# A change to a kernel

A Trainium2 kernel in Tile for eight cores. Each change is traced through the code before it is run; then its result is given, and at the end why.

## The inputs

From the reference program:

~~~python
D_MODEL = 1024
BATCH = 1
SEQ = 512
DEPTH = 1
CHUNK = 64
PLE_DIM = 256
HEAD_DIM = 64
SWA_HEADS = 8
SWA_KV_HEADS = 2
SWA_GROUP = SWA_HEADS // SWA_KV_HEADS
WINDOW = 128
SWA_BLOCK = WINDOW
FOX_HEADS = 8
FOX_BLOCK = 128
D_FF = 4 * D_MODEL
N_BRANCH = 2
RMS_EPS = 1e-6
SWA_Q = SWA_HEADS * HEAD_DIM
SWA_KV = SWA_KV_HEADS * HEAD_DIM
FOX_W = FOX_HEADS * HEAD_DIM
GATE_W = N_BRANCH * D_MODEL
SPLIT_POINTS = tuple(np.cumsum([SWA_Q, SWA_KV, SWA_KV, FOX_W, FOX_W, FOX_W, FOX_HEADS]).tolist())
D_IN = SPLIT_POINTS[-1] + GATE_W
kernel_name = "hybrid_swa_sink_fox_gated_block"
_drawn_inputs = setup_float32
def setup_float32(seed: int = 0) -> dict:
    key = jax.random.key(0)
    ks = jax.random.split(key, 18)
    def dense(k, fan_in, fan_out):
        return jax.random.normal(k, (DEPTH, fan_in, fan_out), jnp.float32) * fan_in ** -0.5
    def gain(k, shape):
        return 1.0 + 0.02 * jax.random.normal(k, shape, jnp.float32)
    return {
        "x": jax.random.normal(ks[0], (BATCH, SEQ, D_MODEL), jnp.float32),
        "p": jax.random.normal(ks[1], (DEPTH, BATCH, SEQ, PLE_DIM), jnp.float32),
        "g_mix": gain(ks[2], (DEPTH, D_MODEL)),
        "w_in": dense(ks[3], D_MODEL, D_IN),
        "b_forget": 3.0 + 0.5 * jax.random.normal(ks[4], (DEPTH, FOX_HEADS), jnp.float32),
        "swa_sinks": 0.5 * jax.random.normal(ks[5], (DEPTH, SWA_HEADS), jnp.float32),
        "w_br_swa": dense(ks[6], SWA_Q, D_MODEL),
        "w_br_fox": dense(ks[7], FOX_W, D_MODEL),
        "w_mix_out": dense(ks[8], D_MODEL, D_MODEL),
        "g_mlp": gain(ks[9], (DEPTH, D_MODEL)),
        "w_ff1": dense(ks[10], D_MODEL, D_FF),
        "w_ff2": dense(ks[11], D_FF, D_MODEL),
        "g_ple": gain(ks[12], (DEPTH, D_MODEL)),
        "w_ple_gate": dense(ks[13], D_MODEL, D_MODEL),
        "w_ple_proj": dense(ks[14], PLE_DIM, D_MODEL),
        "g_final": gain(ks[15], (D_MODEL,)),
    }
def setup_float32(seed=0):
    import zlib
    import numpy as np
    out = dict(_drawn_inputs(seed))
    spreads = {}
    factors = {'g_mix': 7.913,
     'swa_sinks': 8.0,
     'g_mlp': 9.432,
     'g_ple': 200.0,
     'g_final': 23.847,
     'p': 8.0,
     'w_ple_gate': 8.0,
     'w_ple_proj': 8.0}
    for name, (base, spread) in spreads.items():
        noise = np.random.default_rng([zlib.crc32(name.encode()), seed]).standard_normal(out[name].shape)
        drawn = base * np.exp(spread * noise) if base else spread * noise
        out[name] = __import__('jax').numpy.asarray(drawn.astype(out[name].dtype))
    for name, factor in factors.items():
        out[name] = (out[name] * factor).astype(out[name].dtype)
    return out
def setup_inputs():
    return {k: jnp.asarray(v).astype(jnp.bfloat16) for k, v in setup_float32(0).items()}
~~~

## The kernel

This version passes the check below.

~~~python
import concourse.bass as bass
from concourse import mybir
from concourse.masks import make_identity
BF = mybir.dt.bfloat16
F16 = mybir.dt.float16
F32 = mybir.dt.float32
AF = mybir.ActivationFunctionType
ALU = mybir.AluOpType
AX = mybir.AxisListType
ET = mybir.EngineType
ALL8 = ("core_a", "core_b", "hbm")
GROUPS = [list(range(8))]
EPS = 1e-6
NEG = -1e30
LNEXP = "natural_log_exp_and_others"
SIGM = "sigmoid_and_others"
def input_shard_spec():
    return {
        "p": (None, None, ALL8, None),
        "x": (None, ALL8, None),
        "b_forget": (None, ALL8),
        "swa_sinks": (None, ALL8),
        "w_ff1": (None, None, ALL8),
        "w_ff2": (None, ALL8, None),
    }
def kernel(tc, ins, outs):
    nc = tc.nc
    with (
        tc.sbuf_pool(name="sb", bufs=1) as sb,
        tc.sbuf_pool(name="wk", bufs=3) as wk,
        tc.psum_pool(name="ps", bufs=1) as pp,
        tc.manual_schedule(engines={ET.PE, ET.Activation, ET.DVE, ET.SP}),
    ):
        body(tc, nc, ins, outs[0], sb, wk, pp)
def body(tc, nc, ins, out, sb, wk, pp):
    V, S, G, T, D = nc.vector, nc.scalar, nc.gpsimd, nc.tensor, nc.sync
    def psA(name, dt=F32, shape=(128, 512)):
        return pp.tile(list(shape), dt, name=name, tag="A", bufs=4)
    def psB(name, dt=F32, shape=(128, 512)):
        return pp.tile(list(shape), dt, name=name, tag="B", bufs=2)
    def psC(name, dt=F32, shape=(128, 512)):
        return pp.tile(list(shape), dt, name=name, tag="C", bufs=2)
    def after(later, earlier):
        tc.add_manual_dep(later.ins, earlier.ins.name,
                          mybir.DependencyInfo(mybir.DependencyClass.Sync, mybir.DependencyReason.DATA),
                          reason="order of loads")
        return later
    S.preload_act_table_set(LNEXP)
    xo = sb.tile([64, 1024], BF, name="xo")
    S.dma_start(out=xo[:], in_=ins["x"][0])
    graw = sb.tile([8, 4, 128], BF, name="graw")
    gnames = ("g_mix", "g_mlp", "g_ple", "g_final")
    def load_g(i):
        src = ins[gnames[i]][:] if i == 3 else ins[gnames[i]][0]
        return (S if i == 0 else D).dma_start(out=graw[:, i, :], in_=src.rearrange("(k p) -> k p", p=128))
    load_g(0)
    bfo = sb.tile([128, 1], BF, name="bfo")
    S.dma_start(out=bfo[:], in_=ins["b_forget"][:, :].to_broadcast([128, 1]))
    wbr = sb.tile([128, 8, 1024], BF, name="wbr", tag="big16")
    def load_br(h):
        D.dma_start(out=wbr[0:64, h:h + 2, :], in_=ins["w_br_swa"][0, h * 64:(h + 2) * 64].rearrange("(h d) n -> d h n", d=64))
        D.dma_start(out=wbr[64:128, h:h + 2, :], in_=ins["w_br_fox"][0, h * 64:(h + 2) * 64].rearrange("(h d) n -> d h n", d=64))
    pid = D.partition_id()
    QA, QB, LA, LB, KH, KL, KB = (sb.tile([128, 512], F16, name=nm) for nm in ("QA", "QB", "LA", "LB", "KH", "KL", "KB"))
    sph = sb.tile([128, 4, 128], F16, name="sph")
    vz = sb.tile([128, 4, 3, 64], F16, name="vz")
    sinkc = sb.tile([128, 1], BF, name="sinkc")
    G.memset(sinkc[:], 0.0)
    w_in = ins["w_in"][0].rearrange("(k p) n -> p k n", p=128)
    wq = sb.tile([128, 8, 128], BF, name="wq")
    wkk = sb.tile([128, 8, 128], BF, name="wkk")
    wv = sb.tile([128, 8, 128], BF, name="wv")
    wf = sb.tile([128, 8, 1], BF, name="wf")
    wg = sb.tile([128, 8, 256], BF, name="wg")
    kv = (pid // 4) * 64
    D.dma_start(out=wq[:, :, 0:64], in_=w_in[:, :, bass.ds(pid * 64, 64)])
    D.dma_start(out=wq[:, :, 64:128], in_=w_in[:, :, bass.ds(pid * 64 + 768, 64)])
    D.dma_start(out=wkk[:, :, 0:64], in_=w_in[:, :, bass.ds(kv + 512, 64)])
    D.dma_start(out=wkk[:, :, 64:128], in_=w_in[:, :, bass.ds(pid * 64 + 1280, 64)])
    D.dma_start(out=wf[:], in_=w_in[:, :, bass.ds(pid + 2304, 1)])
    zero = sb.tile([128, 512], BF, name="zero")
    V.memset(zero[:], 0.0)
    slopes = sb.tile([128, 8], F32, name="slopes")
    for h in range(8):
        V.memset(slopes[:, h:h + 1], 2.0 ** (-(h + 1)))
    pid_s = S.partition_id()
    myslope = sb.tile([128, 1], F32, name="myslope")
    S.copy(myslope[:], slopes[:, bass.ds(pid_s, 1)])
    onesb = sb.tile([128, 128], BF, name="onesb")
    V.memset(onesb[:], 1.0)
    eps = sb.tile([128, 1], F32, name="eps")
    V.memset(eps[:], EPS)
    ramp = sb.tile([128, 32], BF, name="ramp")
    V.tensor_tensor_scan(ramp[:], onesb[:, 0:32], zero[:, 0:32], 0.0, op0=ALU.add, op1=ALU.add)
    rampT = sb.tile([128, 32], BF, name="rampT")
    V.transpose(rampT[:], ramp[:])
    idb = sb.tile([128, 128], BF, name="idb")
    V.memset(idb[:], 0.0)
    for i in range(4):
        r = slice(32 * i, 32 * i + 32)
        V.tensor_tensor(idb[r, r], ramp[r, :], rampT[r, :], op=ALU.is_equal)
    def warm(n, w=512):
        t = psB("warm")
        for _ in range(n):
            T.matmul(t[:, 0:w], zero[:, 0:128], zero[:, 0:w], start=True, stop=True)
    warm(4)
    xops = [psA("xops", BF, (128, 4, 64)) for _ in range(2)]
    for k in range(8):
        T.transpose(xops[k // 4][:, k % 4, :], xo[:, k * 128:(k + 1) * 128], idb[0:64, 0:64])
    gps = psC("gps", BF, (128, 4, 8))
    gT = sb.tile([128, 32], F32, name="gT")
    T.transpose(gps[:, 0, :], graw[:, 0, :], idb[0:8, 0:8])
    V.tensor_copy(gT[:, 0:8], gps[:, 0, :])
    def gB(i, k0, k1, w=64):
        return gT[:, 8 * i + k0:8 * i + k1].unsqueeze(2).to_broadcast([128, k1 - k0, w])
    def rstd_tail(sp, nm):
        ln = sb.tile([128, 64], F32, name="ln" + nm)
        S.activation(ln[:], sp[:], AF.Ln, bias=eps[:], scale=1.0 / 1024)
        r = sb.tile([128, 64], F32, name="r" + nm)
        S.activation(r[:], ln[:], AF.Exp, scale=-0.5)
        return r
    def stat_mm(sp, sq, k0, k1):
        for k in range(k0, k1):
            T.matmul(sp[:], onesb[:], sq[:, k, :], start=k == 0, stop=k == 7)
    H = ((0, 4), (4, 8))
    PIECES = ((0, 2), (2, 4), (4, 8))
    def norm_mul(nm, hg, r):
        u = []
        for i, (a, b) in enumerate(PIECES):
            t = sb.tile([128, b - a, 64], F16, name=f"{nm}{i}")
            last = V.tensor_tensor(t[:], hg[:, a:b, :], r[:].unsqueeze(1).to_broadcast([128, b - a, 64]), op=ALU.mult)
            u.append(t)
        return u, last
    def gather_u(u, nm, tag):
        res = []
        for i, (a, b) in enumerate(PIECES):
            t = sb.tile([128, b - a, 8, 64], F16, name=f"{nm}{i}", tag=f"{tag}{i}")
            with tc.collective(replica_groups=GROUPS, shared_outs=[t[:]], sems=1, stream=f"{nm}{i}") as cc:
                (recv,) = cc.sems
                inc = cc.remote_dma_broadcast_einops(t[:], u[i][:], remote_sem=recv, repeat="R p k f -> S p k R f")
                cc.wait_inc(recv, inc, acquire=[t[:]])
            res += [t[:, k] for k in range(b - a)]
        return res
    sq1 = sb.tile([128, 8, 64], BF, name="sq1")
    xg = sb.tile([128, 8, 64], F32, name="xg")
    ssp1 = psC("ssp1", F32, (128, 64))
    for i, (a, b) in enumerate(H):
        S.activation(sq1[:, a:b], xops[i][:], AF.Square)
        V.tensor_tensor(xg[:, a:b], xops[i][:], gB(0, a, b), op=ALU.mult)
        if i == 0:
            warm(1, 128)
        stat_mm(ssp1, sq1, a, b)
    r1 = rstd_tail(ssp1, "1")
    u1, last_u1 = norm_mul("u1", xg, r1)
    warm(5)
    ua = gather_u(u1, "ua", "ug")
    def load_w(t, ap, k0, k1, dep=None):
        r = ap.rearrange("(k p) n -> p k n", p=128)
        i = D.dma_start(out=t[:, k0:k1, :], in_=r[:, k0:k1, :])
        if dep is not None:
            after(i, dep)
    after(D.dma_start(out=wv[:, :, 0:64], in_=w_in[:, :, bass.ds(kv + 640, 64)]), last_u1)
    D.dma_start(out=wv[:, :, 64:128], in_=w_in[:, :, bass.ds(pid * 64 + 1792, 64)])
    D.dma_start(out=sinkc[0:1, :], in_=ins["swa_sinks"][:, :])
    for i in range(2):
        D.dma_start(out=wg[:, i * 4:i * 4 + 4, :], in_=w_in[:, i * 4:i * 4 + 4, bass.ds(pid * 256 + 2312, 256)])
    for i in range(1, 4):
        load_g(i)
    po = sb.tile([64, 256], BF, name="po")
    D.dma_start(out=po[:], in_=ins["p"][0, 0])
    for h in range(0, 8, 2):
        load_br(h)
    wmix = sb.tile([128, 8, 1024], BF, name="wmix")
    for k in range(0, 4):
        load_w(wmix, ins["w_mix_out"][0], k, k + 1)
    tri = sb.tile([128, 512], F16, name="tri")
    G.memset(tri[:], 1.0)
    G.affine_select(out=tri[:], in_=tri[:], compare_op=ALU.is_ge, fill=0.0, base=0,
                    pattern=[[1, 512]], channel_multiplier=-1)
    cmask = sb.tile([128, 128], BF, name="cmask")
    G.memset(cmask[:], 0.0)
    G.affine_select(out=cmask[:], in_=cmask[:], compare_op=ALU.is_ge, fill=NEG, base=0,
                    pattern=[[-1, 128]], channel_multiplier=1)
    dist = sb.tile([128, 256], F32, name="dist")
    G.iota(dist[:], [[-1, 256]], base=128, channel_multiplier=1, allow_small_or_imprecise_dtypes=True)
    idh = sb.tile([128, 128], F16, name="idh")
    V.tensor_copy(idh[:], idb[:])
    dmask = sb.tile([128, 256], BF, name="dmask")
    V.scalar_tensor_tensor(dmask[:], dist[:], -1.0, dist[:], op0=ALU.mult, op1=ALU.min)
    V.memset(dmask[0:64, 192:256], NEG)
    V.memset(dmask[64:128, 0:64], NEG)
    dslope = sb.tile([128, 128], BF, name="dslope")
    V.tensor_scalar(dslope[:], idb[:], myslope[:], None, op0=ALU.mult)
    losel = sb.tile([64, 1], F32, name="losel")
    V.memset(losel[:], 0.0)
    V.memset(losel[0:2, :], -1.0)
    V.memset(losel[0:1, :], 0.0)
    V.memset(sph[:], 0.0)
    G.memset(QA[64:128, :], 0.0)
    G.memset(LA[64:128, :], 0.0)
    G.memset(LB[0:64, :], 0.0)
    G.memset(LB[0:3, :], 1.0)
    G.memset(QB[0:64, :], 0.0)
    G.memset(vz[:, :, 1, :], 0.0)
    qp = psA("qp")
    kp = psA("kp")
    def qk_mm(w, p, k0, k1):
        for k in range(k0, k1):
            T.matmul(p[:], w[:, k, :], ua[k], start=k == 0, stop=k == 7)
    def f_mm():
        for t in range(4):
            for k in range(8):
                T.matmul(fps[:, t:t + 1], ua[k][:, 2 * t:2 * t + 2, :], wf[:, k, :], start=k == 0, stop=k == 7)
    vps = []
    def v_mm(i):
        p = psB("vps", F32, (128, 2, 128))
        for t in range(2):
            for k in range(8):
                T.matmul(p[:, t, :], ua[k][:, 4 * i + 2 * t:4 * i + 2 * t + 2, :], wv[:, k, :], start=k == 0, stop=k == 7)
        vps.append(p)
    A_, B_, ALL = slice(0, 64), slice(64, 128), slice(0, 128)
    def hi_part(hi, p, r, sc=1.0):
        S.activation(hi[r, :], p[r, :], AF.Copy, scale=sc)
    def lo_part(lo, p, hi, r, sc=1.0):
        V.scalar_tensor_tensor(lo[r, :], p[r, :], sc, hi[r, :], op0=ALU.mult, op1=ALU.subtract)
    fps = psC("fps", F32, (128, 4))
    lf, na, sp = (sb.tile([128, 4], F32, name=nm) for nm in ("lf", "na", "sp"))
    def sp_in():
        V.tensor_scalar(lf[:], fps[:], bfo[:], None, op0=ALU.add)
        V.scalar_tensor_tensor(na[:], lf[:], -1.0, lf[:], op0=ALU.mult, op1=ALU.min)
    def sp_act():
        S.activation(na[:], na[:], AF.Exp)
        S.activation(na[:], na[:], AF.Ln, bias=1.0)
    def sp_hi():
        V.scalar_tensor_tensor(sp[:], lf[:], 0.0, na[:], op0=ALU.min, op1=ALU.subtract)
        V.tensor_scalar(sph[:, :, 0:2], sp[:].unsqueeze(2).to_broadcast([128, 4, 2]), -1.0, None, op0=ALU.mult)
        V.scalar_tensor_tensor(sph[:, :, 2], sp[:], -1.0, sph[:, :, 0], op0=ALU.mult, op1=ALU.subtract)
    def v_out(eng, i):
        (S.copy if eng is S else V.tensor_copy)(vz[:, 2 * i:2 * i + 2, 0:3:2, :],
                                                vps[i][:].rearrange("p t (h d) -> p t h d", h=2))
    cps = psC("cps")
    chi = sb.tile([64, 512], F16, name="chi")
    def dec_mm():
        for t in range(4):
            T.matmul(cps[:, t * 128:512], sph[:, t, :], tri[:, 0:512 - t * 128], start=t == 0, stop=t == 3)
    def c_hi():
        S.copy(chi[:], cps[0:64, :])
    def c_lo():
        V.scalar_tensor_tensor(KB[0:64, :], chi[:], losel[:], cps[0:64, :], op0=ALU.mult, op1=ALU.add)
    def kb_copy():
        G.tensor_copy(KB[64:128, :], KH[64:128, :])
    oT = psC("oT")
    oS = sb.tile([128, 512], F16, name="oS")
    gsend = sb.tile([128, 2, 512], F16, name="gsend")
    class Unit:
        def __init__(self, half, n):
            self.half, self.n = half, n
            self.kb0 = (n - 1 if n else 0) if half == 0 else 0
            self.nk = n + 1 - self.kb0
            self.w = self.nk * 128
        def scores(self):
            qs = slice(self.n * 128, (self.n + 1) * 128)
            ks = slice(self.kb0 * 128, (self.n + 1) * 128)
            w = self.w
            s = self.s = psA("s")
            if self.half == 0:
                T.matmul(s[:, 0:w], QA[:, qs], KH[:, ks], start=True, stop=False)
                T.matmul(s[:, 0:w], LA[:, qs], KH[:, ks], start=False, stop=False)
                T.matmul(s[:, 0:w], QA[:, qs], KL[:, ks], start=False, stop=False)
                T.matmul(s[:, 0:w], dslope[:], dmask[:, 256 - w:256], start=False, stop=True)
                T.matmul(s[:, w:w + 1], onesb[:], sinkc[:], start=True, stop=True)
                self.we = w + 1
            else:
                T.matmul(s[:, 0:w], QB[:, qs], KH[:, ks], start=True, stop=False)
                T.matmul(s[:, 0:w], QB[:, qs], KL[:, ks], start=False, stop=False)
                T.matmul(s[:, w - 128:w], idb[:], cmask[:], start=False, stop=False)
                T.matmul(s[:, 0:w], LB[:, qs], KB[:, ks], start=False, stop=True)
                self.we = w
        def rmax(self):
            self.nm = wk.tile([128, 1], F32, name="nm", bufs=6)
            V.tensor_reduce(self.nm[:], self.s[:, 0:self.we], axis=AX.X, op=ALU.max, negate=True)
        def exp(self):
            self.P = wk.tile([128, 513], F16, name="P", bufs=6)
            self.rs = wk.tile([128, 1], F32, name="rs", bufs=6)
            S.activation(self.P[:, 0:self.we], self.s[:, 0:self.we], AF.Exp, bias=self.nm[:], accum_out=self.rs[:])
        def diag(self):
            rc = wk.tile([128, 1], F32, name="rc", bufs=6)
            V.reciprocal(rc[:], self.rs[:])
            self.dr = wk.tile([128, 128], F16, name="dr", bufs=6)
            V.tensor_scalar(self.dr[:], idh[:], rc[:], None, op0=ALU.mult)
        def trans(self):
            self.pt = psB("pt")
            for j in range(self.nk):
                T.matmul(self.pt[:, j * 128:(j + 1) * 128], self.P[:, j * 128:(j + 1) * 128], self.dr[:], start=True, stop=True)
        def evac(self, eng):
            self.PT = wk.tile([128, 512], F16, name="PT", bufs=8)
            (S.copy if eng is S else V.tensor_copy)(self.PT[:, 0:self.w], self.pt[:, 0:self.w])
        def pv(self):
            h, n = self.half, self.n
            for j in range(self.nk):
                T.matmul(oT[:, n * 128:(n + 1) * 128], vz[:, self.kb0 + j, h:h + 2, :],
                         self.PT[:, j * 128:(j + 1) * 128], start=False, stop=False, skip_group_check=True)
    gall = sb.tile([128, 16, 64], F16, name="gall")
    def gate_act(b, gp):
        r = S.activation(gsend[:, b, :], gp[:], AF.Sigmoid)
        dst = gall[:].rearrange("p (r b) f -> p b r f", b=2)[:, b]
        with tc.collective(replica_groups=GROUPS, shared_outs=[gall[:]], sems=1, stream=f"g{b}") as cc:
            (recv,) = cc.sems
            inc = cc.remote_dma_broadcast_einops(dst, gsend[:, b, :], remote_sem=recv, rearrange="R p (S f) -> S p R f")
            cc.wait_inc(recv, inc, acquire=[dst])
        return r
    A = [Unit(0, n) for n in range(4)]
    B = [Unit(1, n) for n in range(4)]
    T.matmul(oT[:], zero[:, 0:128], zero[:], start=True, stop=False, skip_group_check=True)
    gp = [psC("gp0"), None]
    def gate_part(b, k0, k1):
        if gp[b] is None:
            gp[b] = psA("gp1")
        for k in range(k0, k1):
            T.matmul(gp[b][:], wg[:, k, b * 128:(b + 1) * 128], ua[k], start=k == 0, stop=k == 7)
    qk_mm(wkk, kp, 0, 2)
    qk_mm(wq, qp, 0, 2)
    qk_mm(wq, qp, 2, 4)
    qk_mm(wkk, kp, 2, 4)
    f_mm()
    qk_mm(wq, qp, 4, 8)
    sp_in()
    sp_act()
    sp_hi()
    qk_mm(wkk, kp, 4, 8)
    hi_part(QB, qp, B_, 0.125)
    hi_part(QA, qp, A_, 0.125)
    lo_part(LB, qp, QB, B_, 0.125)
    dec_mm()
    hi_part(KH, kp, ALL)
    lo_part(LA, qp, QA, A_, 0.125)
    v_mm(0)
    kb_copy()
    c_hi()
    lo_part(KL, kp, KH, ALL)
    c_lo()
    A[3].scores()
    v_out(V, 0)
    A[2].scores()
    A[3].rmax()
    B[3].scores()
    A[2].rmax()
    A[3].exp()
    A[2].exp()
    A[3].diag()
    B[2].scores()
    B[3].rmax()
    A[3].trans()
    gate_part(0, 0, 2)
    A[2].diag()
    B[3].exp()
    B[2].rmax()
    B[0].scores()
    A[1].scores()
    A[3].evac(S)
    B[3].diag()
    B[2].exp()
    B[0].rmax()
    v_mm(1)
    A[1].rmax()
    B[0].exp()
    B[2].diag()
    A[1].exp()
    B[0].diag()
    B[3].trans()
    v_out(V, 1)
    B[1].scores()
    B[3].evac(S)
    A[1].diag()
    B[0].trans()
    A[3].pv()
    A[0].scores()
    B[1].rmax()
    B[0].evac(S)
    A[1].trans()
    B[2].trans()
    B[1].exp()
    A[0].rmax()
    B[0].pv()
    gate_part(0, 2, 4)
    A[1].evac(V)
    A[0].exp()
    B[2].evac(V)
    A[1].pv()
    A[2].trans()
    B[3].pv()
    B[1].diag()
    A[2].evac(S)
    B[2].pv()
    A[0].diag()
    B[1].trans()
    A[2].pv()
    A[0].trans()
    B[1].evac(V)
    gate_part(0, 4, 6)
    A[0].evac(S)
    B[1].pv()
    V.tensor_copy(oS[:, 128:512], oT[:, 128:512])
    A[0].pv()
    S.preload_act_table_set(SIGM)
    last_o = V.tensor_copy(oS[:, 0:128], oT[:, 0:128])
    oall = sb.tile([128, 8, 64], F16, name="oall")
    with tc.collective(replica_groups=GROUPS, shared_outs=[oall[:]], sems=1, stream="o") as cc:
        (recv,) = cc.sems
        inc = cc.remote_dma_broadcast_einops(oall[:], oS[:], remote_sem=recv, rearrange="R p (S f) -> S p R f")
        cc.wait_inc(recv, inc, acquire=[oall[:]])
    gate_part(0, 6, 8)
    last_g = gate_act(0, gp[0])
    gate_part(1, 0, 2)
    gate_part(1, 2, 4)
    gate_part(1, 4, 6)
    gate_part(1, 6, 8)
    last_g = gate_act(1, gp[1])
    S.preload_act_table_set(LNEXP)
    for k in range(4, 8):
        load_w(wmix, ins["w_mix_out"][0], k, k + 1, {4: last_o, 6: last_g}.get(k))
    w1 = sb.tile([128, 8, 512], BF, name="w1")
    for k in range(0, 8, 2):
        load_w(w1, ins["w_ff1"][0], k, k + 2)
    wproj = sb.tile([128, 2, 1024], BF, name="wproj")
    load_w(wproj, ins["w_ple_proj"][0], 0, 2)
    t1 = sb.tile([128, 8, 64], F16, name="t1")
    t2 = sb.tile([128, 8, 64], F16, name="t2")
    mixed = sb.tile([128, 8, 64], F16, name="mixed")
    for a, b in H:
        ya = psA("ya", F32, (128, 4, 64))
        yb = psA("yb", F32, (128, 4, 64))
        for m in range(a, b):
            ms = slice(m * 128, (m + 1) * 128)
            for h in range(8):
                T.matmul(ya[:, m - a, :], wbr[0:64, h, ms], oall[0:64, h, :], start=h == 0, stop=h == 7)
                T.matmul(yb[:, m - a, :], wbr[64:128, h, ms], oall[64:128, h, :], start=h == 0, stop=h == 7)
        V.tensor_tensor(t1[:, a:b], ya[:], gall[:, a:b, :], op=ALU.mult)
        V.tensor_tensor(t2[:, a:b], yb[:], gall[:, 8 + a:8 + b, :], op=ALU.mult)
        V.tensor_tensor(mixed[:, a:b], t1[:, a:b], t2[:, a:b], op=ALU.add)
    def proj64(p, w, src, k0, k1, m0=0, m1=8):
        for m in range(m0, m1):
            for k in range(k0, k1):
                T.matmul(p[:, m - m0, :], w[:, k, m * 128:(m + 1) * 128], src[:, k, :], start=k == k0, stop=k == k1 - 1)
    mp = []
    for a, b in H:
        p = psB("mp", F32, (128, 4, 64))
        T.matmul(p[:], zero[:, 0:128], zero[:, 0:256], start=True, stop=False, skip_group_check=True)
        for m in range(a, b):
            T.matmul(p[:, m - a, :], xo[:, m * 128:(m + 1) * 128], idb[0:64, 0:64], start=False, stop=False, skip_group_check=True)
        mp.append(p)
    gps = psC("gps2", BF, (128, 3, 8))
    for i in range(3):
        T.transpose(gps[:, i, :], graw[:, 1 + i, :], idb[0:8, 0:8])
    V.tensor_copy(gT[:, 8:32], gps[:])
    pops = psC("pops", BF, (128, 2, 64))
    for k in range(2):
        T.transpose(pops[:, k, :], po[:, k * 128:(k + 1) * 128], idb[0:64, 0:64])
    poT = sb.tile([128, 2, 64], BF, name="poT")
    V.tensor_copy(poT[:], pops[:])
    def mix_mm(i, k0, k1):
        a, b = H[i]
        for m in range(a, b):
            for k in range(k0, k1):
                T.matmul(mp[i][:, m - a, :], wmix[:, k, m * 128:(m + 1) * 128], mixed[:, k, :], start=False, stop=False,
                         skip_group_check=True)
    h1 = sb.tile([128, 8, 64], F32, name="h1")
    hg1 = sb.tile([128, 8, 64], F32, name="hg1")
    sq2 = sb.tile([128, 8, 64], BF, name="sq2")
    ssp2 = psC("ssp2", F32, (128, 64))
    mix_mm(0, 0, 4)
    mix_mm(1, 0, 4)
    mix_mm(0, 4, 8)
    mix_mm(1, 4, 8)
    for i, (a, b) in enumerate(H):
        S.activation(sq2[:, a:b], mp[i][:], AF.Square)
        V.tensor_tensor(hg1[:, a:b], mp[i][:], gB(1, a, b), op=ALU.mult)
        stat_mm(ssp2, sq2, a, b)
    r2 = rstd_tail(ssp2, "2")
    u2, last_u2 = norm_mul("u2", hg1, r2)
    for i, (a, b) in enumerate(H):
        S.copy(h1[:, a:b], mp[i][:])
    ub = gather_u(u2, "ub", "ug")
    w2 = sb.tile([128, 4, 1024], BF, name="w2")
    for k in range(4):
        load_w(w2, ins["w_ff2"][0], k, k + 1, last_u2 if k == 0 else None)
    wple = sb.tile([128, 8, 1024], BF, name="wple")
    for k in range(8):
        load_w(wple, ins["w_ple_gate"][0], k, k + 1)
    pjp = psC("pjp", F32, (128, 8, 64))
    for m in range(8):
        for k in range(2):
            T.matmul(pjp[:, m, :], wproj[:, k, m * 128:(m + 1) * 128], poT[:, k, :], start=k == 0, stop=k == 1)
    pj = sb.tile([128, 8, 64], F32, name="pj")
    S.copy(pj[:], pjp[:])
    warm(2)
    aT = sb.tile([128, 4, 512], F16, name="aT")
    fp = [psA("fp") for _ in range(4)]
    for k0, k1 in ((0, 2), (2, 4)):
        for m in range(4):
            for k in range(k0, k1):
                T.matmul(fp[m][:], w1[:, k, m * 128:(m + 1) * 128], ub[k], start=k == 0, stop=False)
    for m in range(4):
        for k in range(4, 8):
            T.matmul(fp[m][:], w1[:, k, m * 128:(m + 1) * 128], ub[k], start=False, stop=k == 7)
        rl = wk.tile([128, 512], F16, name="rl")
        S.activation(rl[:], fp[m][:], AF.Relu, scale=1.0 / 16)
        V.tensor_tensor(aT[:, m, :], rl[:], rl[:], op=ALU.mult)
    CH = [(0, 2), (2, 4), (4, 6), (6, 7), (7, 8)]
    recvs = []
    h2 = sb.tile([128, 8, 64], F32, name="h2")
    hg2 = sb.tile([128, 8, 64], F32, name="hg2")
    sq3 = sb.tile([128, 8, 64], BF, name="sq3")
    ssp3 = psC("ssp3", F32, (128, 64))
    def ff2_mm(dp, m, k0, k1, t0=0, t1=512):
        for k in range(k0, k1):
            T.matmul(dp[:], w2[:, k, m * 128:(m + 1) * 128], aT[:, k, t0:t1], start=k == 0, stop=k == 3)
    def ff2_chunk(c):
        a, b = CH[c]
        n = b - a
        ds_ = wk.tile([128, n, 512], F16, name=f"ds{n}", bufs=3 if n == 2 else 2)
        if c == 4:
            for i, (f, t0) in enumerate(((V.tensor_copy, 0), (S.copy, 256))):
                dp = psA("dp", F32, (128, 256))
                ff2_mm(dp, a, 0, 4, t0, t0 + 256)
                f(ds_[:, 0, t0:t0 + 256], dp[:])
        elif c == 0:
            dps = [psA("dp") for _ in range(2)]
            for k0, k1 in ((0, 3), (3, 4)):
                for m in range(2):
                    ff2_mm(dps[m], m, k0, k1)
            V.tensor_copy(ds_[:, 0, :], dps[0][:])
            S.copy(ds_[:, 1, :], dps[1][:])
        else:
            for m in range(a, b):
                dp = psA("dp")
                ff2_mm(dp, m, 0, 4)
                if m % 2 or m == 6:
                    S.copy(ds_[:, m - a, :], dp[:])
                else:
                    V.tensor_copy(ds_[:, m - a, :], dp[:])
        dr_ = wk.tile([128, 8, n, 64], F16, name=f"drr{n}", bufs=3 if n == 2 else 2)
        with tc.collective(replica_groups=GROUPS, shared_outs=[dr_[:]], sems=1, stream=f"d{c}") as cc:
            (recv,) = cc.sems
            inc = cc.remote_dma_broadcast_einops(dr_[:], ds_[:], remote_sem=recv, rearrange="R p m (S f) -> S p R m f")
            cc.wait_inc(recv, inc, acquire=[dr_[:]])
        recvs.append(dr_)
    def sum_chunk(c):
        a, b = CH[c]
        sp2 = psB("sp2", F32, (128, b - a, 64))
        for r in range(8):
            T.matmul(sp2[:], idh[:], recvs[c][:, r, :, :], start=r == 0, stop=r == 7)
        V.scalar_tensor_tensor(h2[:, a:b, :], sp2[:], 256.0, h1[:, a:b, :], op0=ALU.mult, op1=ALU.add)
        S.activation(sq3[:, a:b], h2[:, a:b], AF.Square)
    for c in range(5):
        ff2_chunk(c)
    for c in range(4):
        sum_chunk(c)
    V.tensor_tensor(hg2[:, 0:4], h2[:, 0:4], gB(2, 0, 4), op=ALU.mult)
    sum_chunk(4)
    V.tensor_tensor(hg2[:, 4:8], h2[:, 4:8], gB(2, 4, 8), op=ALU.mult)
    stat_mm(ssp3, sq3, 0, 7)
    warm(1)
    stat_mm(ssp3, sq3, 7, 8)
    warm(4)
    r3 = rstd_tail(ssp3, "3")
    S.preload_act_table_set(SIGM)
    u3 = sb.tile([128, 8, 64], F16, name="u3")
    for a, b in H:
        V.tensor_tensor(u3[:, a:b], hg2[:, a:b], r3[:].unsqueeze(1).to_broadcast([128, 4, 64]), op=ALU.mult)
    th3 = sb.tile([128, 8, 64], F32, name="th3")
    ad = sb.tile([128, 8, 64], F32, name="ad")
    h3 = sb.tile([128, 8, 64], F32, name="h3")
    hg3 = sb.tile([128, 8, 64], BF, name="hg3")
    sq4 = sb.tile([128, 8, 64], BF, name="sq4")
    ssp4 = psC("ssp4", F32, (64, 1))
    PARTS = ((0, 3), (3, 6), (6, 8))
    lps = []
    for a, b in PARTS:
        lp = psA("lp", F32, (128, b - a, 64))
        proj64(lp, wple, u3, 0, 8, a, b)
        lps.append(lp)
    ops = [psB("op", BF, (64, 512)) for _ in range(2)]
    for i, (a, b) in enumerate(PARTS):
        S.activation(th3[:, a:b], lps[i][:], AF.Sigmoid)
        if i == 1:
            S.activation(sq4[:, 0:3], h3[:, 0:3], AF.Square)
        V.tensor_tensor(ad[:, a:b], th3[:, a:b], pj[:, a:b], op=ALU.mult)
        V.tensor_tensor(h3[:, a:b], ad[:, a:b], h2[:, a:b], op=ALU.add)
        if i == 1:
            G.tensor_tensor(sq4[:, a:b], h3[:, a:b], h3[:, a:b], op=ALU.mult)
        if i == 2:
            S.preload_act_table_set(LNEXP)
            V.tensor_tensor(sq4[:, a:b], h3[:, a:b], h3[:, a:b], op=ALU.mult)
        (V if i == 2 else G).tensor_tensor(hg3[:, a:b], h3[:, a:b], gB(3, a, b), op=ALU.mult)
    for k in range(8):
        T.matmul(ssp4[:], sq4[:, k, :], onesb[:, 0:1], start=k == 0, stop=k == 7)
        if k == 2:
            warm(1)
    for k in range(8):
        T.transpose(ops[k // 4][:, k % 4 * 128:k % 4 * 128 + 128], hg3[:, k, :], idb[:])
    r4 = sb.tile([64, 1], F32, name="r4")
    ln4 = sb.tile([64, 1], F32, name="ln4")
    S.activation(ln4[:], ssp4[:], AF.Ln, bias=eps[0:64], scale=1.0 / 1024)
    S.activation(r4[:], ln4[:], AF.Exp, scale=-0.5)
    ob = sb.tile([64, 1024], BF, name="ob")
    S.activation(ob[:, 0:512], ops[0][:], AF.Copy, scale=r4[:])
    V.tensor_scalar(ob[:, 512:1024], ops[1][:], r4[:], None, op0=ALU.mult)
    oall2 = sb.tile([64, 8, 1024], BF, name="oall2", tag="big16")
    with tc.collective(replica_groups=GROUPS, shared_outs=[oall2[:]], sems=1, stream="z") as cc:
        (recv,) = cc.sems
        inc = cc.remote_dma_broadcast_einops(oall2[:], ob[:], remote_sem=recv, repeat="R p f -> S p R f")
        cc.wait_inc(recv, inc, acquire=[oall2[:]])
    ov = out[0].rearrange("(r p) f -> p r f", p=64)
    D.dma_start(out=ov[:, 0:4], in_=oall2[:, 0:4])
    S.dma_start(out=ov[:, 4:8], in_=oall2[:, 4:8])
~~~

## The check

Each version is built for the chip and then run in the instruction-level simulator with its race detector on. The run must end, and the outputs must be finite and agree with the reference within bounds. A version can fail by a data race, a semaphore race, a deadlock, NaN or inf, wrong values, a read of memory that it has not written, or a refusal by the build. The simulator fills memory that was never written with NaN and refuses most reads of bytes that still belong to an earlier tile. Tile gives a tile its slot at its first write; tiles of one tag take their slots in the order in which the code first writes them, while other ready work may be reordered; a deadlock over slots is found when the kernel is built.

## Change 1, to the kernel above

~~~diff
--- before.py
+++ after.py
@@ -1,5 +1,6 @@
 import concourse.bass as bass
 from concourse import mybir
+from concourse.libnrt import PhysicalAddress, get_dma_mask_from_physical, logical_to_physical_core_id
 from concourse.masks import make_identity
 BF = mybir.dt.bfloat16
 F16 = mybir.dt.float16
@@ -609,8 +610,16 @@
     oall2 = sb.tile([64, 8, 1024], BF, name="oall2", tag="big16")
     with tc.collective(replica_groups=GROUPS, shared_outs=[oall2[:]], sems=1, stream="z") as cc:
         (recv,) = cc.sems
-        inc = cc.remote_dma_broadcast_einops(oall2[:], ob[:], remote_sem=recv, repeat="R p f -> S p R f")
-        cc.wait_inc(recv, inc, acquire=[oall2[:]])
+        for arm in tc.SwitchCoreId([ET.Pool], n=256):
+            rank = arm.logical % 8
+            def phys(r):
+                return logical_to_physical_core_id(arm.logical - rank + r, arm.node_id_4)
+            to = PhysicalAddress.from_phys(phys(0), node_id=arm.node_id_4)
+            cc.remote_dma(oall2[:, rank, :], ob[:], remote_sem=recv, pid=to.pnc, routing_id=to.rid,
+                          dma_engine_mask=get_dma_mask_from_physical(arm.pa.phys, to.phys))
+            if rank == 0:
+                n = sum(get_dma_mask_from_physical(phys(r), to.phys).bit_count() for r in range(8))
+                cc.wait_inc(recv, n, acquire=[oall2[:]])
     ov = out[0].rearrange("(r p) f -> p r f", p=64)
     D.dma_start(out=ov[:, 0:4], in_=oall2[:, 0:4])
     S.dma_start(out=ov[:, 4:8], in_=oall2[:, 4:8])
~~~

### Trace

1. The diff, in order.
 - Import hunk: adds `PhysicalAddress, get_dma_mask_from_physical, logical_to_physical_core_id`; no memory touched.
 - Send hunk: removes one `remote_dma_broadcast_einops` from `ob` into `oall2` on all ranks, and one `wait_inc(recv, inc, acquire=[oall2[:]])` run on every core.
 - It adds a Pool switch of 256 arms. Each arm has `rank = arm.logical % 8`, a `cc.remote_dma` into `oall2[:, rank, :]` at the core `phys(0)`, and, only if `rank == 0`, a `wait_inc` for `n`.
 - Buffers: `ob` [64,1024] BF, `oall2` [64,8,1024] BF, tag "big16" shared with `wbr`. Semaphore: `recv` of stream "z". The two output DMAs after it are unchanged.

2. Shapes of the new send. `oall2[:, rank, :]` is [64,1024] bf16 and `ob[:]` is [64,1024] bf16, 2048 bytes per partition on each side. For rank 0 the destination is bytes 0..2047 of each row, for rank 3 bytes 6144..8191, for rank 7 bytes 14336..16383. The eight slices are disjoint and cover the 16384 bytes. Row block `r` is then stored through `ov = out[0].rearrange("(r p) f -> p r f", p=64)`, so rank r supplies tokens 64r..64r+63, the same layout as the removed `"R p f -> S p R f"`. The layout matches.

3. Who is addressed? For `arm.logical` = 0, rank 0, `phys(0)` is logical 0. For logical 5, rank 5, `arm.logical - rank + 0` = 0, so logical core 0 again. For logical 13, rank 5, the target is logical 8, the first core of that group of eight. So each group's rank 0 receives all eight blocks, its own included, and ranks 1 to 7 receive none. The removed broadcast filled `S`, every core.

4. Does rank 0's count match? Its wait sums `get_dma_mask_from_physical(phys(r), to.phys).bit_count()` over r = 0..7. Each sender uses `get_dma_mask_from_physical(arm.pa.phys, to.phys)`, with `arm.pa.phys` plausibly equal to its own `phys(rank)`. If each engine in a mask increments `recv` once, the sum is the full total, so the wait cannot pass early on partial arrivals. The body of `cc.remote_dma` is left out, so its increment unit is not settled by the printed lines; the construction is at least consistent.

5. Could the remote writes land on rank 0 while it still reads `wbr`? `oall2` takes the "big16" slot of `wbr` (8 x 1024 x 2 = 16384 bytes per partition). The last reads of `wbr` are the `ya`/`yb` matmuls. The context still declares `shared_outs=[oall2[:]]`, and a collective has ready signals for which its peers wait. That declaration is unchanged, so the receiver's slot remains guarded as far as the printed lines show.

6. Is `ob` complete before the Pool arm sends it? It is written by `S.activation(ob[:, 0:512], ...)` and `V.tensor_scalar(ob[:, 512:1024], ...)`. Tile tracks the source operand of the send and emits the cross-engine waits, and no later instruction writes `ob`. Nothing overwrites the source while it is in flight.

7. What went with the removed wait? On every core it both waited for `recv` and named `oall2` as acquired before the two reads:
 `D.dma_start(out=ov[:, 0:4], in_=oall2[:, 0:4])` and `S.dma_start(out=ov[:, 4:8], in_=oall2[:, 4:8])`.
 On rank 0 the arm waits for `n` and then leaves the switch; SP and Activation can be held behind Pool. On rank 1 the arm issues one send and ends, with no wait. The DMAs stand outside the switch and no condition on the core guards them, so they run there too.

8. What does rank 1 read? Search for writers of its `oall2`: the only lines that write the tile are the eight `cc.remote_dma` calls, and step 3 sends all of them to rank 0. Not even its own `ob` is copied locally. Rank 4 and rank 7 are in the same state. Their `oall2` is therefore read in full, 64 partitions by 16384 bytes, without a write.

9. What do those bytes hold? The slot last held `wbr`, loaded by `load_br(h)` for h = 0, 2, 4, 6 over partitions 0..127 and all eight heads. Partitions 0..63 hold `w_br_swa` rows. So the bytes are finite weights, not NaN, and they still belong to the earlier tile. The simulator refuses such a read.

10. Could it be harmless, if only rank 0's `out` is compared? Even so, the DMA instruction runs on ranks 1 to 7 and reads stale bytes; the refusal concerns the read, not the comparison. Build-time tracking does not help: the acquire traced in the rank 0 arms can make Tile regard the tile as written, so the build may accept it, yet at run time the other arms write nothing.

11. Could a hang come first? Ranks 1 to 7 wait on nothing new, and rank 0 receives from all eight in the collective. Each send is issued before the sender's reads, so a failing read on rank 1 does not need rank 0 to have received its blocks. No cycle appears.

12. Could the builder refuse the switch? The arms use Pool, which can issue DMAs, and both operands lie in SBUF. The helper code for `SwitchCoreId` and a conditional `wait_inc` is left out; no printed rule is broken.

13. Weighing. Rank 0's data path looks sound. On ranks 1 to 7 the read in step 8 has no writer on any schedule, and it precedes any comparison of outputs. If the stale read were not refused, those cores would store weights as output, giving wrong values if they are compared. The forecast is a refused read of `oall2` on a core other than rank 0, where the bytes still hold `wbr`.

Verdict before the run: it reads memory that it has not written, or goes out of bounds (chance of passing: 12 in 100).

### Result

The version read memory that it had not written, or went out of bounds.

~~~text
concourse.bass_interp.WorkerFailure: Worker process crashed during simulation: 2 (exit code 1), 3 (exit code 1), 4 (exit code 1), 5 (exit code 1), 6 (exit code 1), 7 (exit code 1), 8 (exit code 1)
Worker 2 raised RuntimeError: Attempt to read data for sbuf tensor oall2_1276 (id: 158) accessed memory that's potentially conflicting with
- wbr_112 (line 60, id: 9)
(The other workers' errors are in this exception's `raised`, and on stderr.)
~~~

## Why change 1 failed

Another version passed the same check. Against the failing version:

~~~diff
--- before.py
+++ after.py
@@ -621,5 +621,6 @@
                 n = sum(get_dma_mask_from_physical(phys(r), to.phys).bit_count() for r in range(8))
                 cc.wait_inc(recv, n, acquire=[oall2[:]])
     ov = out[0].rearrange("(r p) f -> p r f", p=64)
-    D.dma_start(out=ov[:, 0:4], in_=oall2[:, 0:4])
-    S.dma_start(out=ov[:, 4:8], in_=oall2[:, 4:8])
+    with tc.If(pid == 0):
+        D.dma_start(out=ov[:, 0:4], in_=oall2[:, 0:4])
+        D.dma_start(out=ov[:, 4:8], in_=oall2[:, 4:8])
~~~

Change 1 replaces a broadcast that filled `oall2` on every core with `cc.remote_dma(oall2[:, rank, :], ob[:], ...)` whose target is always `phys(0)`, that is `arm.logical - rank`, the rank 0 core of the group. The eight slices therefore all land on rank 0. On ranks 1 to 7 no line writes `oall2`, yet `D.dma_start(out=ov[:, 0:4], in_=oall2[:, 0:4])` and the matching `S.dma_start` stand outside the switch and run on every core.

`oall2` shares tag "big16" with `wbr` in a pool with `bufs=1`, so on those cores the bytes still hold `wbr`. The read is refused, and the message names exactly `oall2_1276` against `wbr_112`. Seven workers, 2 to 8, crashed, which fits ranks 1 to 7; that worker 1 is rank 0 is likely, not printed.

The repair puts both stores under `tc.If(pid == 0)`, so only the core that receives the blocks reads them. That cures the read. Moving the second store from `S` to `D` accompanies it.

The rule comes from the message: like most reads of bytes still owned by an earlier tile, this one is refused. The check is the simulator's; without it ranks 1 to 7 would store `w_br_swa` rows into their own `out`; the code shows wrong data there, harmful wherever those outputs are used.

The trace in hindsight. Steps 3, 8 and 9 decided it: all sends go to rank 0, the stores run everywhere, and the slot last held `wbr`.

Step 7 is false in part: the removed wait "on every core it both waited for `recv`", and rank 0's arm "waits for `n` and then leaves the switch". `cc.wait_inc` executes nothing by default; later accesses of `oall2` wait. After the join they wait for the largest announced count. Step 7's "with no wait" is true of rank 1's arm, but its stores do wait, for the largest `n`, with the join padding its count.

Steps 4 and 12 rested on helper code left out; the passing version keeps those lines, which settles step 12 for the build and step 4 for the simulator only. Step 11's freedom from deadlock holds there too: the stores on ranks 1 to 7 do wait, but the join supplies the count.

To carry over. When an all-core broadcast becomes a send to one core, list every later read of the destination tile and check that it runs only on the core that receives; a padded wait count supplies no data on the others.
